# A change to a kernel

A Trainium2 kernel in Tile. Each change is traced through the code before it is run; then its result is given, and at the end why.

## The inputs

From the reference program:

~~~python
D_MODEL = 1024
BATCH = 1
SEQ = 128
DEPTH = 2
DEC_BATCH = 1
DEC_SEQ = 512
PAST_LEN = 128
GRID_W = 64
ATTN_BLOCK = 128
WINDOW = 128
SGU_CHUNK = 128
RET_CHUNK = 128
HEAD_DIM = 64
GROUP_WIDTH = D_MODEL // 4
A_HEADS = GROUP_WIDTH // HEAD_DIM
A_KV_HEADS = A_HEADS // 2
A_GROUP = A_HEADS // A_KV_HEADS
B_HEADS = 4
B_HEAD_DIM = GROUP_WIDTH // B_HEADS
C_HEADS = 4
C_HEAD_DIM = GROUP_WIDTH // C_HEADS
D_GROUPS = 4
D_GROUP_DIM = GROUP_WIDTH // D_GROUPS
POOL_WINDOWS = (2, 4, 8, 16)
D_FF = 2816
CONV_W = 3
ROPE_BASE = 10000.0
LN_EPS = 1e-5
NEG_INF = -1e30
SPLIT_SIZES = (GROUP_WIDTH, A_KV_HEADS * HEAD_DIM, A_KV_HEADS * HEAD_DIM,
               GROUP_WIDTH, GROUP_WIDTH,
               GROUP_WIDTH, GROUP_WIDTH, GROUP_WIDTH, GROUP_WIDTH, GROUP_WIDTH,
               GROUP_WIDTH)
IN_WIDTH = sum(SPLIT_SIZES)
kernel_name = "hybrid_prefix_diffusion_step"
F32 = jnp.float32
_first_inputs = setup_inputs
_narrow_inputs = setup_inputs
~~~

The reference program's inputs, by name, type and shape:

~~~text
x_prompt: float32 [1, 128, 1024]
x_sample: float32 [1, 512, 1024]
cache_attn_k: float32 [1, 2, 128, 2, 64]
cache_attn_v: float32 [1, 2, 128, 2, 64]
state_ret: float32 [1, 2, 2, 4, 64, 64]
c: float32 [1, 1024]
c_ctx: float32 [1024]
w_ada: float32 [2, 1024, 6144]
b_ada: float32 [2, 6144]
w_in: float32 [2, 1024, 2560]
w_out: float32 [2, 1024, 1024]
attn_sink: float32 [2, 4]
sgu_norm_w: float32 [2, 256]
sgu_norm_b: float32 [2, 256]
sgu_ws: float32 [2, 4, 128, 128]
sgu_bs: float32 [2, 4, 128]
ret_decay: float32 [2, 2, 4]
ret_gn_w: float32 [2, 2, 256]
pool_w: float32 [2, 4, 64, 64]
pool_scale: float32 [2, 256]
ffn_up: float32 [2, 1024, 5632]
ffn_conv_w: float32 [2, 3, 5632]
ffn_conv_b: float32 [2, 5632]
ffn_down: float32 [2, 2816, 1024]
ln_w: float32 [2, 2, 1024]
ln_b: float32 [2, 2, 1024]
~~~

## The kernel

This version passes the check below. Parts that the changes do not touch are left out, as marked.

~~~python
import math
from contextlib import ExitStack
import concourse.bass as bass
import concourse.tile as tile
from concourse import mybir
from concourse._compat import with_exitstack
F32 = mybir.dt.float32
F32R = mybir.dt.float32r
AF = mybir.ActivationFunctionType
ALU = mybir.AluOpType
AX = mybir.AxisListType
P = 128
D = 1024
KD = D // P
DEPTH = 2
NLAT = 512
DFF = 2816
KF = DFF // P
HD = 64
EPS = 1e-5
ALPHA = (2.0 * DEPTH) ** 0.25
SPLITS = (256, 128, 128, 256, 256, 256, 256, 256, 256, 256, 256)
OFFS = [sum(SPLITS[:i]) for i in range(len(SPLITS))]
O_QA, O_KA, O_VA, O_UB, O_VB, O_QC, O_KC, O_VC, O_GF, O_GB, O_PD = OFFS
POOL_WINDOWS = (2, 4, 8, 16)
W = 642
NT = 5
SPLIT_COL = 386
UW = 664
C_ID, C_BD, C_MASK, C_RELF, C_TRIF, C_RELB, C_TRIB = 0, 128, 256, 768, 896, 1024, 1152
C_IQ, C_KC, C_COS, C_SIN, C_PF = 1280, 1536, 1538, 2050, 2562
C_N = 2594
def tcol(t):
    return 0 if t == 0 else 130 + (t - 1) * P
def cond_of(t):
    return 0 if t == 0 else 1
def make_consts():
# ... lines 38 to 57 left out
    for p in range(P):
# ... lines 59 to 63 left out
        c[p, C_SIN:C_SIN + NLAT] = -s if (d % half) < 16 else s
    for g, win in enumerate(POOL_WINDOWS):
        n = P
        tt = np.arange(n)
        cnt = np.minimum(tt + win // 2, n) - np.maximum(tt - win // 2, 0)
        fac = (f32(win) / cnt.astype(f32)).astype(f32)
        rows = slice((g % 2) * HD, (g % 2) * HD + HD)
        b = C_PF + (g // 2) * 16
# ... lines 72 to 75 left out
def kernel_body(
    ctx, tc, x_prompt, x_sample, cache_k, cache_v, state_ret, c_lat, c_ctx,
    w_ada, b_ada, w_in, w_out, attn_sink, sgu_nw, sgu_nb, sgu_ws, sgu_bs, ret_decay, ret_gn_w,
    pool_w, pool_scale, ffn_up, ffn_conv_w, ffn_conv_b, ffn_down, ln_w, ln_b, consts,
    y_prompt, y_sample, new_k, new_v, new_s,
):
    nc = tc.nc
    V, S, G, T = nc.vector, nc.scalar, nc.gpsimd, nc.tensor
    load, side = nc.sync.dma_start, nc.gpsimd.dma_start
    NW, NU = 12, 23
    one = ctx.enter_context(tc.tile_pool(name="one", bufs=1))
    par = ctx.enter_context(tc.tile_pool(name="par", bufs=2))
    stg = ctx.enter_context(tc.tile_pool(name="stg", bufs=3))
    wp = ctx.enter_context(tc.tile_pool(name="wp", bufs=NW))
    up = ctx.enter_context(tc.tile_pool(name="up", bufs=NU))
    sm = ctx.enter_context(tc.tile_pool(name="sm", bufs=8))
    pp = ctx.enter_context(tc.tile_pool(name="pp", bufs=8, space=bass.MemoryType.PSUM))
    drm = ctx.enter_context(tc.tile_pool(name="drm", bufs=2, space=bass.MemoryType.DRAM))
    cnt = [0]
    def nm(p):
        cnt[0] += 1
        return f"{p}{cnt[0]}"
    def unit(shape, name="u"):
        u = up.tile([P, UW], F32, tag="u", name=nm(name))[:, 0:math.prod(shape[1:])]
        if len(shape) == 3:
            u = u.rearrange("p (a b) -> p a b", b=shape[2])
        elif len(shape) == 4:
            u = u.rearrange("p (a b c) -> p a b c", b=shape[2], c=shape[3])
        return u
    def small(n, name="s"):
        return sm.tile([P, n], F32, tag=f"s{n}", name=nm(name))
    def bank(n=512, name="m"):
        return pp.tile([P, 512], F32, tag="m", name=nm(name))[:, 0:n]
    ident = one.tile([P, P], F32, name="ident")
    bd = one.tile([P, P], F32, name="bd")
    epsb = one.tile([P, 1], F32, name="epsb")
    mhalf = one.tile([P, 4], F32, name="mhalf")
    zero = one.tile([P, 2 * KD], F32, name="zero")
    hh = one.tile([P, KD, W], F32R, name="hh")
    hl = one.tile([P, KD, W], F32R, name="hl")
    y8 = one.tile([P, KD, W], F32, name="y8")
    cs = one.tile([P, KD, 2], F32, name="cs")
    scT = one.tile([P, KD, 32], F32, name="scT")
# ... lines 119 to 125 left out
    class Cols:
        n = 2
        def __init__(self, src, c0, regroup=False):
            self.src, self.c0, self.regroup = src, c0, regroup
        def dma(self):
            self.st = stg.tile([P, KD, 256], F32, tag="st", name=nm("st"))
            load(out=self.st, in_=self.src[:, self.c0:self.c0 + 256].rearrange("(k p) c -> p k c", p=P))
        def view(self, u):
            if self.regroup:
                v = self.st.rearrange("p k (kv g d) -> p k kv g d", kv=2, g=2)[:, :, :, u, :]
                return v, (KD, P), lambda w: w.rearrange("p k (kv d) -> p k kv d", kv=2)
            return self.st[:, :, u * P:(u + 1) * P], (KD, P), None
    class Vals(Cols):
        def view(self, u):
            return self.st[:, 4 * u:4 * u + 4, :], (4, 256), None
    class Rows:
        def __init__(self, chunks):
            self.chunks, self.n = chunks, len(chunks) // 2
        def dma(self):
            self.st = stg.tile([P, 4, 512], F32, tag="st", name=nm("st"))
            for j, pieces in enumerate(self.chunks):
                for p0, p1, ap in pieces:
                    load(out=self.st[p0:p1, j, :], in_=ap)
        def view(self, u):
            return self.st[:, 2 * u:2 * u + 2, :], (2, 512), None
    class Later:
        n = 0
        def __init__(self, dma):
            self.dma = dma
    class AdaStage:
        n = 0
        def __init__(self, l, b, k):
            self.l, self.b, self.k = l, b, k
        def dma(self):
            self.st = stg.tile([P, 4, 512], F32, tag="st", name=nm("st"))
            wv = w_ada[self.l].rearrange("(p k) (j n) -> k p j n", k=KD, n=512)
            load(out=self.st, in_=wv[self.k][:, 4 * self.b:4 * self.b + 4, :])
    def split(view, shape, sub, eng):
        wh = wp.tile([P] + list(shape), F32R, tag="w", name=nm("wh"))
        wl = wp.tile([P] + list(shape), F32R, tag="w", name=nm("wl"))
        oh, of, ol = wh, wh.bitcast(F32), wl
        if sub is not None:
            oh, of, ol = sub(oh), sub(of), sub(ol)
        S.activation(out=oh, in_=view, func=AF.Copy)
        eng.tensor_tensor(out=ol, in0=view, in1=of, op=ALU.subtract)
        return wh, wl
    class Stream:
        NB = 3
        def __init__(self):
            self.stages, self.i_dma, self.i_split, self.u_split = [], 0, 0, 0
            self.ready, self.live = [], 0
            self.pool_share = self.clock = self.count = 0
        def add(self, *st):
            self.stages += st
        def start(self):
            while self.i_dma < min(self.NB, len(self.stages)):
                self._dma()
        def _dma(self):
            if self.i_dma < len(self.stages):
                st = self.stages[self.i_dma]
                st.dma()
                st.born = self.clock
                self.i_dma += 1
        def advance(self, limit=99, age=2):
            self.clock += 1
            while self.i_split < self.i_dma and limit > 0:
                st = self.stages[self.i_split]
                if isinstance(st, Later):
                    self.i_split += 1
                    self._dma()
                    continue
                if isinstance(st, AdaStage):
                    if self.clock - st.born < age:
                        break
                    ada_step(st)
                    self.i_split += 1
                    self._dma()
                    limit -= 1
                    continue
                if self.live >= NW // 2:
                    break
                self.count += 1
                eng = G if self.pool_share and self.count % self.pool_share == 0 else V
                self.ready.append(split(*st.view(self.u_split), eng))
                self.live += 1
                limit -= 1
                self.u_split += 1
                if self.u_split == st.n:
                    self.i_split += 1
                    self.u_split = 0
                    self._dma()
        def take(self):
            while not self.ready:
                self.advance(1, 0)
            return self.ready.pop(0)
        def free(self, n=1, limit=99):
            self.live -= n
            self.advance(limit)
    ws = Stream()
    class Ada:
        pass
    adas = {}
    def ada_new(l):
        a = Ada()
        a.modT = par.tile([P, 4, KD, 2], F32, tag="modT", name=nm("modT"))
        a.scratch = drm.tile([2, 2, D], F32, tag="gs", name=nm("gs"))
        adas[l] = a
    def ada_step(st):
        l, b, k = st.l, st.b, st.k
        if l not in adas:
            ada_new(l)
        a = adas[l]
        if k == 0:
            a.row = unit([P, 512], name="row")
            G.memset(a.row, 0.0)
            src = b_ada[l, 2048 * b:2048 * (b + 1)].rearrange("(j n) -> j n", n=512)
            for j in range(4):
                side(out=a.row[32 * j:32 * j + 2, :], in_=src[j].partition_broadcast(2))
            a.ps = bank(name="ada")
        for j in range(4):
            T.matmul(a.ps[32 * j:32 * j + 32, :], scT[:, k, :], st.st[:, j, :],
                     start=(k == 0), stop=(k == KD - 1), tile_position=(0, 32 * j))
        if k == KD - 1:
            V.tensor_tensor(out=a.row, in0=a.ps, in1=a.row, op=ALU.add)
            pending.append([2, lambda: ada_finish(a, b)])
    pending = []
    def flush(now=False):
        for p in list(pending):
            p[0] -= 1
            if now or p[0] <= 0:
                pending.remove(p)
                p[1]()
    def ada_finish(a, b):
        for gate, j0 in {0: [], 1: [(0, 0)], 2: [(1, 2)]}[b]:
            for jj in range(2):
                j = j0 + jj
                side(out=a.scratch[gate, :, jj * 512:(jj + 1) * 512], in_=a.row[32 * j:32 * j + 2, :])
        pt = bank(name="adaT")
        ptv = pt.rearrange("p (q j c) -> p q j c", q=4, j=4)
        for q in range(4):
            T.transpose(pt[:, q * P:(q + 1) * P], a.row[:, q * P:(q + 1) * P], ident)
        for j0, s in {0: [(0, 0), (2, 1)], 1: [(2, 2)], 2: [(0, 3)]}[b]:
            for jj in range(2):
                V.tensor_copy(out=a.modT[:, s, 4 * jj:4 * jj + 4, :], in_=ptv[:, :, j0 + jj, 0:2])
    def gate_tiles(a, gate, h):
        out = []
        for cnd in range(2):
            g = unit([P, 512], name="gate")
            side(out=g, in_=a.scratch[gate, cnd, h * 512:(h + 1) * 512].partition_broadcast(P))
            out.append(g)
        return out
    def params(l):
        rows = unit([P, P], name="prow")
        side(out=rows[0:16, :], in_=ln_w[l].rearrange("a (m p) -> (a m) p", p=P))
        side(out=rows[16:32, :], in_=ln_b[l].rearrange("a (m p) -> (a m) p", p=P))
        side(out=rows[32:34, :], in_=pool_scale[l].rearrange("(m p) -> m p", p=P))
        side(out=rows[34:38, :], in_=ret_gn_w[l].rearrange("a (m p) -> (a m) p", p=P))
        cr = unit([P, 2, P], name="crow")
        side(out=cr[0:88, 0, :], in_=ffn_conv_w[l, 0:2].rearrange("t (f p) -> (t f) p", p=P))
        side(out=cr[0:44, 1, :], in_=ffn_conv_w[l, 2].rearrange("(f p) -> f p", p=P))
        side(out=cr[44:88, 1, :], in_=ffn_conv_b[l].rearrange("(f p) -> f p", p=P))
        return rows, cr
    def params_tiles():
        return (par.tile([P, 38], F32, tag="prm", name=nm("prm")),
                par.tile([P, 4, 44], F32, tag="cwT", name=nm("cwT")))
    def params2(rc, prm, cwT):
        rows, cr = rc
        pt = bank(name="prT")
        T.transpose(pt[:, 0:38], rows[0:38, :], ident[0:38, 0:38])
        T.transpose(pt[:, 128:216], cr[0:88, 0, :], ident[0:88, 0:88])
        T.transpose(pt[:, 256:344], cr[0:88, 1, :], ident[0:88, 0:88])
        V.tensor_copy(out=prm, in_=pt[:, 0:38])
        V.tensor_copy(out=cwT[:, 0:2, :], in_=pt[:, 128:216].rearrange("p (t f) -> p t f", t=2))
        V.tensor_copy(out=cwT[:, 2:4, :], in_=pt[:, 256:344].rearrange("p (t f) -> p t f", t=2))
    def mods(a, prm_ln, which):
        sh, sc = a.modT[:, 2 * which], a.modT[:, 2 * which + 1]
        s = par.tile([P, KD, 2], F32, tag=f"ms{which}", name=nm("ms"))
        V.tensor_scalar(out=s, in0=sc, scalar1=1.0, scalar2=None, op0=ALU.add)
        if prm_ln is None:
            return s, sh
        w, bb = prm_ln
        bcol = par.tile([P, KD, 2], F32, tag=f"mb{which}", name=nm("mb"))
        V.tensor_tensor(out=bcol, in0=s, in1=bb.unsqueeze(2).to_broadcast([P, KD, 2]), op=ALU.mult)
        V.tensor_tensor(out=bcol, in0=bcol, in1=sh, op=ALU.add)
        V.tensor_tensor(out=s, in0=s, in1=w.unsqueeze(2).to_broadcast([P, KD, 2]), op=ALU.mult)
        return s, bcol
    def rstd_of(var, name="rs"):
        v = small(1, name + "v")
        V.tensor_scalar(out=v, in0=var, scalar1=EPS, scalar2=None, op0=ALU.add)
        r = small(1, name)
        G.tensor_tensor(out=r, in0=v, in1=mhalf[:, 0:1], op=ALU.pow)
        return r
    xs = {}
    res = {}
    stats = {}
    def load_res(src, h, only=None, dma=None):
        for t in range(NT) if only is None else (only,):
            x = unit([P, 512], name="xr")
            (dma or side)(out=x, in_=src(t)[:, h * 512:(h + 1) * 512])
            xs[t, h] = x
    def gated(t, ps, gates):
        tmp = unit([P, 512], name="rt")
        V.tensor_tensor(out=tmp, in0=ps, in1=gates[cond_of(t)], op=ALU.mult)
        return tmp
    def resid(t, h, ps, gates, scaled, tmp=None):
        x = xs[t, h]
        if tmp is None:
            tmp = gated(t, ps, gates)
        if scaled:
            V.tensor_tensor(out=x, in0=x, in1=tmp, op=ALU.add)
        else:
            V.scalar_tensor_tensor(out=x, in0=x, scalar=ALPHA, in1=tmp, op0=ALU.mult, op1=ALU.add)
        if h == 0:
            stats[t] = sm.tile([P, 2, 6], F32, tag="bn", name=nm("bn"))
        V.bn_stats(out=stats[t][:, h, :], in_=x)
    def moments(t):
        mv = small(2, "mv")
        V.bn_aggr(out=mv, in_=stats[t])
        v = small(1, "ve")
        V.tensor_scalar(out=v, in0=mv[:, 1:2], scalar1=EPS, scalar2=None, op0=ALU.add)
        r = small(1, "r")
        G.tensor_tensor(out=r, in0=v, in1=mhalf[:, 0:1], op=ALU.pow)
        return mv, r
    def norm(t):
        mv, r = moments(t)
        neg = small(1, "neg")
        V.tensor_scalar(out=neg, in0=mv[:, 0:1], scalar1=-1.0, scalar2=None, op0=ALU.mult)
        nb = small(1, "nb")
        G.tensor_tensor(out=nb, in0=neg, in1=r, op=ALU.mult)
        rn[t] = (r, nb)
    rn = {}
    def normalize(t):
        r, nb = rn.pop(t)
        for h in range(2):
            S.activation(out=xs[t, h], in_=xs[t, h], func=AF.Identity, scale=r, bias=nb)
    def norm_out(t, lnwb, dst):
        mv, r = moments(t)
        lw, lb = lnwb
        for h in range(2):
            x = xs.pop((t, h))
            V.scalar_tensor_tensor(out=x, in0=x, scalar=mv[:, 0:1], in1=lw[h], op0=ALU.subtract, op1=ALU.mult)
            V.scalar_tensor_tensor(out=x, in0=x, scalar=r, in1=lb[h], op0=ALU.mult, op1=ALU.add)
            load(out=dst(t)[:, h * 512:(h + 1) * 512], in_=x)
    def ln_bcast(l, i):
        out = []
        for src in (ln_w, ln_b):
            hs = []
            for h in range(2):
                u = unit([P, 512], name="lnb")
                side(out=u, in_=src[l, i, h * 512:(h + 1) * 512].partition_broadcast(P))
                hs.append(u)
            out.append(hs)
        return out
    def ln_scale(lnwb):
        for hs in lnwb:
            for u in hs:
                G.tensor_scalar(out=u, in0=u, scalar1=ALPHA, scalar2=None, op0=ALU.mult)
    def affine(t, h, lnwb, dst):
        lw, lb = lnwb
        x = xs.pop((t, h))
        G.tensor_tensor(out=x, in0=x, in1=lw[h], op=ALU.mult)
        G.tensor_tensor(out=x, in0=x, in1=lb[h], op=ALU.add)
        side(out=dst[t][:, h * 512:(h + 1) * 512], in_=x)
    def to_h(t, sb):
        s, b = sb
        c = cond_of(t)
        c0 = tcol(t)
        pts = []
        for half in range(2):
            pt = bank(name="hT")
            for q in range(4):
                T.transpose(pt[:, q * P:(q + 1) * P], xs[t, half][:, q * P:(q + 1) * P], ident)
            pts.append(pt)
        h32 = [unit([P, 4, P], name="h32") for _ in range(2)]
        for half in range(2):
# ... lines 401 to 407 left out
                    S.activation(out=dst, in_=src, func=AF.Identity, scale=s[:, m, c:c + 1], bias=b[:, m, c:c + 1])
            if half == 0:
                S.activation(out=hh[:, 0:4, c0:c0 + P], in_=h32[0], func=AF.Copy)
        V.tensor_tensor(out=hl[:, 0:4, c0:c0 + P], in0=h32[0], in1=hhf[:, 0:4, c0:c0 + P], op=ALU.subtract)
        V.tensor_copy(out=hh[:, 4:8, c0:c0 + P], in_=h32[1])
        V.tensor_tensor(out=hl[:, 4:8, c0:c0 + P], in0=h32[1], in1=hhf[:, 4:8, c0:c0 + P], op=ALU.subtract)
    GA, GB = (0, SPLIT_COL), (SPLIT_COL, W)
    def fm_mms(us, lo, hi):
        pss = [bank(hi - lo, name="fm") for _ in us]
        for k in range(KD):
            for (wh, wl), ps in zip(us, pss):
                T.matmul(ps, wh[:, k, :], hh[:, k, lo:hi], start=(k == 0), stop=False)
                T.matmul(ps, wl[:, k, :], hh[:, k, lo:hi], start=False, stop=False)
                T.matmul(ps, wh[:, k, :], hl[:, k, lo:hi], start=False, stop=(k == KD - 1))
        return pss
    def fm_mm(u, lo, hi):
        return fm_mms([u], lo, hi)[0]
    class Mix:
        pass
    def attn_setup(m, l):
# ... lines 428 to 433 left out
        m.sink = par.tile([P, 4], F32, tag="sink", name=nm("sink"))
# ... lines 435 to 439 left out
    def attn_setup2(m):
        pt = bank(P, name="ckT")
        T.transpose(pt, m.ck, ident)
        V.tensor_copy(out=m.ckT, in_=pt)
    def ret_setup(m, l):
# ... lines 445 to 448 left out
        dec = par.tile([P, 8], F32, tag="dec", name=nm("dec"))
        side(out=dec, in_=ret_decay[l].rearrange("a h -> (a h)").partition_broadcast(P))
        s0s = []
        for d in range(2):
            s0 = sm.tile([P, 2, HD], F32, tag="S", name=nm("S"), bufs=10)
            side(out=s0, in_=state_ret[0, l, d].rearrange("(p a) d e -> (a d) p e", a=2))
            s0s.append(s0)
        yield
        ab = small(8, "ab")
        V.tensor_scalar(out=ab, in0=dec, scalar1=-1.0, scalar2=None, op0=ALU.mult)
        V.tensor_tensor(out=ab, in0=ab, in1=dec, op=ALU.min)
        tt = small(8, "tt")
        S.activation(out=tt, in_=ab, func=AF.Exp)
# ... lines 462 to 474 left out
        lgb = par.tile([P, 8], F32, tag="lgb", name=nm("lgb"))
        V.tensor_scalar(out=lgb, in0=dec, scalar1=0.0, scalar2=None, op0=ALU.min)
        V.tensor_tensor(out=lgb, in0=lgb, in1=acc, op=ALU.subtract)
        lgp = par.tile([P, 4], F32, tag="lgp", name=nm("lgp"))
# ... lines 479 to 481 left out
        m.st = [{}, {}]
# ... lines 483 to 506 left out
        m.cd = par.tile([P, 4], F32, tag="cd", name=nm("cd"))
        S.activation(out=m.cd, in_=lgp, func=AF.Exp, scale=float(P))
        m.kd = par.tile([P, 8], F32, tag="kd", name=nm("kd"))
# ... lines 510 to 528 left out
    def pool_setup(m, l):
        m.pw = par.tile([P, 2, HD], F32, tag="pw", name=nm("pw"))
        side(out=m.pw, in_=pool_w[l].rearrange("(t a) c d -> (a c) t d", a=2))
        m.pf = par.tile([P, 2, 2, 8], F32, tag="pf", name=nm("pf"))
        side(out=m.pf, in_=consts[:, C_PF:C_PF + 32].rearrange("p (t e c) -> p t e c", t=2, e=2))
    SWAP = [(i + 16) % 32 for i in range(32)]
    def rope(m, raw):
        sw = unit([P, NLAT], name="sw")
        V.stream_shuffle(out=sw, in_=raw[:, 130:W], mask=SWAP)
        V.tensor_tensor(out=sw, in0=sw, in1=m.sin, op=ALU.mult)
        G.tensor_tensor(out=raw[:, 130:W], in0=raw[:, 130:W], in1=m.cos, op=ALU.mult)
        V.tensor_tensor(out=raw[:, 130:W], in0=raw[:, 130:W], in1=sw, op=ALU.add)
# ... lines 541 to 554 left out
    def attn_block(m, t):
        c0 = tcol(t)
# ... lines 557 to 565 left out
        for kv in range(2):
            r0 = kv * HD
            for g in range(2):
# ... lines 569 to 572 left out
                while i < nb:
                    kind, bt = blocks[i]
                    w = 2 if kind == "k" and t > 0 and i + 1 < nb and blocks[i + 1] == ("k", bt + 1) else 1
                    rhs = m.ckT[r0:r0 + HD, :] if kind == "c" else m.k[r0:r0 + HD, tcol(bt):tcol(bt) + w * P]
                    T.matmul(ps[:, i * P:(i + w) * P], q, rhs, start=True, stop=True, tile_position=(r0, 0))
                    i += w
                Pt = unit([P, n], name="P")
# ... lines 580 to 582 left out
                else:
                    V.tensor_tensor_reduce(out=Pt, in0=ps, in1=m.mask[:, moff:moff + n], scale=1.0, scalar=-3.0e38,
                                           op0=ALU.add, op1=ALU.max, accum_out=mx[:, h:h + 1])
                Ps.append(Pt)
            if kv == 0:
                yield
# ... lines 589 to 604 left out
        for kv in range(2):
            yield
            for b0 in range(0, nb, 2):
                bs_ = list(range(b0, min(b0 + 2, nb)))
                pt = bank(len(bs_) * 256, name="PT")
                for i, b in enumerate(bs_):
                    for g in range(2):
                        T.transpose(pt[:, (2 * i + g) * P:(2 * i + g + 1) * P],
                                    Ps[kv * 2 + g][:, b * P:(b + 1) * P], ident)
                PT = unit([P, len(bs_) * 256], name="PTs")
# ... lines 615 to 620 left out
        yield
        po = bank(256, name="po")
        for b in range(nb):
            kind, bt = blocks[b]
            for kv in range(2):
                vv = (m.cv if kind == "c" else m.v[:, bt, :])[:, kv * HD:(kv + 1) * HD]
                T.matmul(po[kv * HD:(kv + 1) * HD, :], vv, PTs[kv, b],
                         start=(b == 0), stop=(b == nb - 1), tile_position=(0, kv * HD))
        S.activation(out=y8[:, 0:2, c0:c0 + P], in_=po.rearrange("p (g q) -> p g q", g=2), func=AF.Copy)
    def tm_mm(t, units):
        ps = bank(256, name="tm")
        c0 = tcol(t)
        for k in range(KD):
            wh, wl = units[k // 4]
            T.matmul(ps, hh[:, k, c0:c0 + P], wh[:, k % 4, :], start=(k == 0), stop=False)
            T.matmul(ps, hh[:, k, c0:c0 + P], wl[:, k % 4, :], start=False, stop=False)
            T.matmul(ps, hl[:, k, c0:c0 + P], wh[:, k % 4, :], start=False, stop=(k == KD - 1))
        return ps
    def vb_out(m, t, ps):
        bn = sm.tile([P, 6], F32, tag="bn1", name=nm("bn1"))
        V.bn_stats(out=bn, in_=ps)
# ... lines 642 to 668 left out
    def sgu(m):
        for t0, n in ((0, 1), (1, 4)):
            for p in range(2):
                ps = bank(n * P, name="sg")
                for i in range(n):
                    for a in range(2):
                        h = 2 * p + a
                        T.matmul(ps[a * HD:(a + 1) * HD, i * P:(i + 1) * P], m.vn[t0 + i][:, h * HD:(h + 1) * HD],
                                 m.wsT[:, h, :], start=True, stop=True, tile_position=(0, a * HD))
                c0 = tcol(t0)
                V.tensor_tensor(out=y8[:, 2 + p, c0:c0 + n * P].rearrange("p (n i) -> p n i", n=n),
                                in0=ps.rearrange("p (n i) -> p n i", n=n),
                                in1=m.bs[:, p:p + 1, :].to_broadcast([P, n, P]), op=ALU.add)
    def sgu_gate(p, ps, lo, hi):
        for a, b in ((lo, min(hi, P)), (max(lo, 130), hi)):
            if a < b:
                V.tensor_tensor(out=y8[:, 2 + p, a:b], in0=ps[:, a - lo:b - lo], in1=y8[:, 2 + p, a:b], op=ALU.mult)
    def ret_step(m, d, t, kv):
        s1 = sm.tile([P, 2, HD], F32, tag="S", name=nm("S"), bufs=10)
        for p in range(2):
            V.scalar_tensor_tensor(out=s1[:, p, :], in0=m.st[d][t][:, p, :],
                                   scalar=m.cd[:, d * 2 + p:d * 2 + p + 1],
                                   in1=kv[:, p, :], op0=ALU.mult, op1=ALU.add)
        return s1
    def ret_states(m, l):
        kvp = {}
        prev = None
        def products(t, kt, dirs):
# ... lines 697 to 715 left out
            elif t > 1:
                kk = sm.tile([P, 2, HD], F32, tag="S", name=nm("KV"), bufs=10)
# ... lines 718 to 738 left out
        c0 = tcol(t)
# ... lines 740 to 776 left out
        on = unit([P, 2, 2, P], name="on")
# ... lines 778 to 790 left out
    def pool_in(ps_a, ps_b):
        x = unit([P, 664], name="px")
        for a, b in ((0, 8), (136, 144), (656, 664)):
            G.memset(x[:, a:b], 0.0)
        S.activation(out=x[:, 8:136], in_=ps_a[:, 0:P], func=AF.Copy)
        S.activation(out=x[:, 144:400], in_=ps_a[:, 130:386], func=AF.Copy)
        S.activation(out=x[:, 400:656], in_=ps_b, func=AF.Copy)
        return x
    def pool_mix(m, prm, pt, x):
        n = 664
        lo, hi = 1, n
        s = unit([P, n], name="p2")
        G.tensor_tensor(out=s[:, 1:n], in0=x[:, 0:n - 1], in1=x[:, 1:n], op=ALU.add)
        levels = {2: s}
        for w, sh in ((4, 1), (8, 2), (16, 4)):
            if w > POOL_WINDOWS[2 * pt + 1]:
                break
            lo, hi = lo + sh, hi - sh
            s2 = unit([P, n], name=f"p{w}")
            prev = levels[w // 2]
            G.tensor_tensor(out=s2[:, lo:hi], in0=prev[:, lo - sh:hi - sh], in1=prev[:, lo + sh:hi + sh], op=ALU.add)
            levels[w] = s2
        y = unit([P, n], name="py")
# ... lines 814 to 824 left out
        yield
        while m.scored < NT:
            yield
        for c, k, yo in ((8, P, 0), (144, NLAT, 130)):
            ps = bank(k, name="pp")
            for a in range(2):
                r = slice(a * HD, (a + 1) * HD)
                T.matmul(ps[r, :], m.pw[r, pt, :], y[r, c:c + k], start=True, stop=True,
                         tile_position=(a * HD, a * HD))
            S.activation(out=y8[:, 6 + pt, yo:yo + k], in_=ps, func=AF.Copy, scale=prm[:, 32 + pt:33 + pt])
    lanes, late = [], []
    def lane(*gens):
        lanes.append(list(gens))
    def tick():
        flush()
        if late:
            late.pop(0)()
        for ln in list(lanes):
            while ln:
                try:
                    next(ln[0])
                    break
                except StopIteration:
                    ln.pop(0)
                    if ln:
                        continue
                    break
            if not ln:
                lanes.remove(ln)
    def mixers(l, m, prm):
# ... lines 855 to 857 left out
        raws = [y8[:, 0, :], y8[:, 1, :], unit([P, W], name="k"), unit([P, W], name="v")]
        us = [ws.take(), ws.take()]
        pss = fm_mms(us, *GA)
        for i in range(4):
            if i > 1:
                us.append(ws.take())
                pss.append(fm_mm(us[i], *GA))
            S.activation(out=raws[i][:, 0:SPLIT_COL], in_=pss[i], func=AF.Copy)
            yield "start"
            ws.advance()
        attn_setup2(m)
        lane(ret_setup(m, l))
        for i in range(4):
            ps = fm_mm(us[i], *GB)
            S.activation(out=raws[i][:, SPLIT_COL:W], in_=ps, func=AF.Copy)
            if i < 3:
# ... lines 874 to 877 left out
        def keep(o):
            u = ws.take()
            ps = fm_mm(u, *GA)
            S.activation(out=o[:, 0:SPLIT_COL], in_=ps, func=AF.Copy)
            tick()
            ps = fm_mm(u, *GB)
            V.tensor_copy(out=o[:, SPLIT_COL:W], in_=ps)
            ws.free()
            tick()
            return o
        def vals(fn):
            u2 = [ws.take(), ws.take()]
            for t in range(NT):
                fn(m, t, tm_mm(t, u2))
                if t == NT - 1:
                    ws.free(2)
                tick()
        m.kc = [y8[:, 6, :], y8[:, 7, :]]
        u = ws.take()
        ps = fm_mm(u, *GA)
        S.activation(out=m.kc[0][:, 0:SPLIT_COL], in_=ps, func=AF.Copy)
        tick()
        ps = fm_mm(u, *GB)
# ... lines 901 to 906 left out
        ps = fm_mm(u, *GA)
# ... lines 908 to 910 left out
        ps = fm_mm(u, *GB)
# ... lines 912 to 950 left out
        for p in range(2):
            sgu_gate(p, pa[p], *GA)
        while lanes:
            tick()
        y_split(0)
# ... lines 956 to 961 left out
    def y_split(t):
        c = slice(tcol(t), tcol(t) + P)
        S.activation(out=hh[:, :, c], in_=y8[:, :, c], func=AF.Copy)
        V.tensor_tensor(out=hl[:, :, c], in0=y8[:, :, c], in1=hhf[:, :, c], op=ALU.subtract)
    def conv_a(cwT, f, ps):
        n = SPLIT_COL
        o = unit([P, W], name="cv")
        S.activation(out=o[:, 0:n], in_=ps, func=AF.Identity, scale=cwT[:, 1, f:f + 1], bias=cwT[:, 3, f:f + 1])
        V.scalar_tensor_tensor(out=o[:, 1:n], in0=ps[:, 0:n - 1], scalar=cwT[:, 0, f:f + 1], in1=o[:, 1:n],
                               op0=ALU.mult, op1=ALU.add)
        V.scalar_tensor_tensor(out=o[:, 0:n - 1], in0=ps[:, 1:n], scalar=cwT[:, 2, f:f + 1], in1=o[:, 0:n - 1],
                               op0=ALU.mult, op1=ALU.add)
        bnd = small(1, "bnd")
        V.tensor_scalar(out=bnd, in0=ps[:, n - 1:n], scalar1=cwT[:, 0, f:f + 1], scalar2=cwT[:, 3, f:f + 1],
                        op0=ALU.mult, op1=ALU.add)
        return o, bnd
    def conv_b(cwT, f, ps, o, bnd):
        n = W - SPLIT_COL
        ob = o[:, SPLIT_COL:W]
        S.activation(out=ob[:, 1:n], in_=ps[:, 1:n], func=AF.Identity, scale=cwT[:, 1, f:f + 1], bias=cwT[:, 3, f:f + 1])
        V.scalar_tensor_tensor(out=ob[:, 0:1], in0=ps[:, 0:1], scalar=cwT[:, 1, f:f + 1], in1=bnd,
                               op0=ALU.mult, op1=ALU.add)
        V.scalar_tensor_tensor(out=ob[:, 1:n], in0=ps[:, 0:n - 1], scalar=cwT[:, 0, f:f + 1], in1=ob[:, 1:n],
                               op0=ALU.mult, op1=ALU.add)
        V.scalar_tensor_tensor(out=o[:, SPLIT_COL - 1:W - 1], in0=ps, scalar=cwT[:, 2, f:f + 1],
                               in1=o[:, SPLIT_COL - 1:W - 1], op0=ALU.mult, op1=ALU.add)
    def wout_chunk(l, k, h):
        c = slice(h * 512, h * 512 + 512)
        if k >= 2:
            return [(0, P, w_out[l, k * P:(k + 1) * P, c])]
        return [(kv * HD, kv * HD + HD, w_out[l, kv * P + k * HD:kv * P + (k + 1) * HD, c]) for kv in range(2)]
    for k in range(KD):
        ws.add(AdaStage(0, 0, k))
    def x_rest():
        for t in (3, 4):
            load_res(x_in, 0, t, load)
            load_res(x_in, 1, t, load)
    for l in range(DEPTH):
        win = w_in[l]
        fill = [AdaStage(0, b, k) for b in (1, 2) for k in range(KD)] if l == 0 else []
        for st, n in ((Cols(win, O_QA, True), 0), (Cols(win, O_KA), 0), (Cols(win, O_KC), 0), (Vals(win, O_VC), 1),
                      (Cols(win, O_QC), 2), (Cols(win, O_GF), 2), (Cols(win, O_GB), 3), (Cols(win, O_PD), 3),
                      (Vals(win, O_VB), 3), (Cols(win, O_UB), 2)):
            ws.add(st)
            if l == 0 and st.c0 == O_KA:
                ws.add(Later(x_rest))
            ws.add(*fill[:n])
            fill = fill[n:]
        for h in range(2):
            for k0 in (0, 4):
                ws.add(Rows([wout_chunk(l, k, h) for k in range(k0, k0 + 4)]))
        fill = [AdaStage(l + 1, b, k) for b in range(3) for k in range(KD)] if l + 1 < DEPTH else []
        for fp in range(KF // 2):
            ws.add(Cols(ffn_up[l], fp * 256), *fill[:1])
            ws.add(Cols(ffn_up[l], DFF + fp * 256), *fill[1:2 if fp else 3])
            fill = fill[2 if fp else 3:]
        ws.add(*fill)
        for h in range(2):
            for k0 in range(0, KF, 4):
                ws.add(Rows([[(0, P, ffn_down[l, k * P:(k + 1) * P, h * 512:h * 512 + 512])]
                             for k in range(k0, min(k0 + 4, KF))]))
    def x_in(t):
        return x_prompt[0] if t == 0 else x_sample[0, (t - 1) * P:t * P, :]
    def y_out(t):
        return y_prompt[0] if t == 0 else y_sample[0, (t - 1) * P:t * P, :]
    def x_fm(t):
        for h in range(2):
            pt = bank(name="xT")
            for q in range(4):
                T.transpose(pt[:, q * P:(q + 1) * P], xs[t, h][:, q * P:(q + 1) * P], ident)
            dst = y8[:, 4 * h:4 * h + 4, tcol(t):tcol(t) + P]
            if h == 0:
                V.tensor_copy(out=dst, in_=pt.rearrange("p (q c) -> p q c", q=4))
            else:
                S.activation(out=dst, in_=pt.rearrange("p (q c) -> p q c", q=4), func=AF.Copy)
    def h_first(segs, between=None):
        prev = None
        for k in list(range(KD)) + [None]:
            if k is not None:
                for c, a, b in segs:
                    sc_, sh_ = sb[0][:, k, c:c + 1], sb[1][:, k, c:c + 1]
                    S.activation(out=hh[:, k, a:b], in_=y8[:, k, a:b], func=AF.Identity, scale=sc_, bias=sh_)
                    (V, G)[k % 2].tensor_scalar(out=y8[:, k, a:b], in0=y8[:, k, a:b], scalar1=sc_, scalar2=sh_,
                                                op0=ALU.mult, op1=ALU.add)
            if prev is not None:
                for c, a, b in segs:
                    V.tensor_tensor(out=hl[:, prev, a:b], in0=y8[:, prev, a:b], in1=hhf[:, prev, a:b],
                                    op=ALU.subtract)
            prev = k
            if between:
                between(k)
    load(out=cs[:, :, 0], in_=c_ctx.rearrange("(p k) -> p k", k=KD))
    load(out=cs[:, :, 1], in_=c_lat[0].rearrange("(p k) -> p k", k=KD))
    side(out=ident, in_=consts[:, C_ID:C_ID + P])
    for t in range(3):
        load_res(x_in, 0, t, load)
        load_res(x_in, 1, t, load)
    ws.start()
    S.activation(out=scT[:, :, 0:2], in_=cs, func=AF.Silu)
    for t in range(3):
        ws.advance(1, 0)
        x_fm(t)
    ws.advance(KD - 3, 0)
    rc = params(0)
    flush(True)
    sb = mods(adas[0], None, 0)
    ws.advance(1)
    h_first(((0, 0, P), (1, 130, SPLIT_COL)), lambda k: ws.advance(1) if k in (3, 7) else None)
    prm, cwT = params_tiles()
    late += [lambda: (x_fm(3), x_fm(4)), lambda: h_first(((1, SPLIT_COL, W),)), lambda: params2(rc, prm, cwT)]
    side(out=bd, in_=consts[:, C_BD:C_BD + P])
    for l in range(DEPTH):
        m = Mix()
        for i, _ in enumerate(mixers(l, m, prm)):
            if i and late:
                late.pop(0)()
        xd = drm.tile([NT, P, D], F32, tag="xd", name=nm("xd"))
        src = x_in if l == 0 else (lambda t, x=xd_prev: x[t])
        gates = [gate_tiles(adas[l], 0, 0)]
        load_res(src, 0)
        gates.append(gate_tiles(adas[l], 0, 1))
        load_res(src, 1)
        lnb = ln_bcast(l, 0)
        for h in range(2):
            if h == 1:
                sf = mods(adas[l], (prm[:, 0:8], prm[:, 16:24]), 1)
                ln_scale(lnb)
            us = [ws.take() for _ in range(4)]
            for t in range(NT):
                c0 = tcol(t)
                if h == 0 and 0 < t < NT - 1:
                    y_split(t + 1)
                ps = bank(name="wo")
                for k in range(KD):
                    wh, wl = us[k // 2]
                    T.matmul(ps, hh[:, k, c0:c0 + P], wh[:, k % 2, :], start=(k == 0), stop=False)
                    T.matmul(ps, hh[:, k, c0:c0 + P], wl[:, k % 2, :], start=False, stop=False)
                    T.matmul(ps, hl[:, k, c0:c0 + P], wh[:, k % 2, :], start=False, stop=(k == KD - 1))
                    if h == 0 and t == NT - 1 and k % 2 == 1:
                        ws.free()
                    if h == 1 and k == 1:
                        if t > 1:
                            to_h(t - 2, sf)
# ... lines 1105 to 1113 left out
        LAG = 3
        act, outs, queue = [], {}, []
        nu = 2 * KF
        order = []
        for fp in range(KF // 2):
            order += [(0, 2 * fp), (0, 2 * fp + 1), (1, 2 * fp), (1, 2 * fp + 1)]
        def act_split(k, a, b):
            S.activation(out=hh[:, k % KD, a:b], in_=act[k][:, a:b], func=AF.Copy)
            V.tensor_tensor(out=hl[:, k % KD, a:b], in0=act[k][:, a:b], in1=hhf[:, k % KD, a:b], op=ALU.subtract)
        def finish_b(item, then=None):
# ... lines 1124 to 1129 left out
            if br == 1:
                a, g = outs.pop((0, f)), outs.pop((1, f))
                S.activation(out=a, in_=a, func=AF.Silu)
                dst = y8[:, f - KF + KD, :] if f >= KF - KD else unit([P, W], name="act")
                G.tensor_tensor(out=dst, in0=a, in1=g, op=ALU.mult)
                act.append(dst)
            ws.free()
            flush()
        for i, (br, f) in enumerate(order):
            u = ws.take()
            ps = fm_mm(u, *GA)
            for _ in range(0 if i == 0 else 1 if i < 3 else 2):
                if late:
                    late.pop(0)()
            o, bnd = conv_a(cwT, br * KF + f, ps)
            queue.append(((br, f), u, o, bnd))
            if len(queue) > LAG:
                finish_b(queue.pop(0))
        EARLY = 4
        def early_rest():
            for j in range(EARLY):
                act_split(j, SPLIT_COL, W)
        for j in range(EARLY):
            act_split(j, 0, P)
            act_split(j, 130, SPLIT_COL)
            if queue:
                finish_b(queue.pop(0), early_rest if len(queue) == 0 else None)
        nxt = l + 1 < DEPTH
        gates = gate_tiles(adas[l], 1, 0)
        load_res(lambda t: xd[t], 0)
        if nxt:
            rc = params(l + 1)
            sb = mods(adas[l + 1], (prm[:, 8:16], prm[:, 24:32]), 0)
        xd_prev = drm.tile([NT, P, D], F32, tag="xd", name=nm("xd"))
        TAIL, FIRST = 8, 2
        steps = [(h, k) for h in range(2) for k in range(KF)]
        def prep(i):
            if i < len(steps):
                k = steps[i][1]
                act_split(k, 0, P)
                act_split(k, 130, W)
        AHEAD, done = 6, EARLY
        us = {}
        def dmm(ps, t, k):
            c0 = tcol(t)
            wh, wl = us[k // 2]
            s_ = k % KD
            T.matmul(ps, hh[:, s_, c0:c0 + P], wh[:, k % 2, :], start=(k == 0), stop=False)
            T.matmul(ps, hh[:, s_, c0:c0 + P], wl[:, k % 2, :], start=False, stop=False)
            T.matmul(ps, hl[:, s_, c0:c0 + P], wh[:, k % 2, :], start=False, stop=(k == KF - 1))
        for h in range(2):
            pss = [bank(name="dn") for _ in range(NT)]
            us = {}
            cut = KF if h == 0 else KF - TAIL
            for k in range(KF):
                if k % 2 == 0:
                    us[k // 2] = ws.take()
                if k >= cut or k < FIRST - 1:
                    continue
                if k == FIRST - 1:
                    for ts in (range(3), range(3, NT)):
# ... lines 1191 to 1193 left out
                else:
                    for t in range(NT):
                        dmm(pss[t], t, k)
                if h == 0 and k == KF - 1:
                    tmps = [gated(t, pss[t], gates) for t in range(2)] + [None] * 3
                if k % 2 == 1:
                    ws.free()
                while done < min(len(steps), h * KF + k + 1 + AHEAD):
                    prep(done)
                    done += 1
                if h == 1 and owed:
                    owed.pop(0)()
                if h == 1 and k == 7 and nxt:
                    prm2, cwT2 = params_tiles()
                    params2(rc, prm2, cwT2)
                if h == 1 and k == 9:
                    gates = gate_tiles(adas[l], 1, 1)
                    load_res(lambda t, x=xd: x[t], 1)
                if h == 1 and k == 11:
                    lnb = ln_bcast(l, 1)
                if h == 1 and k == cut - 1 and nxt:
                    ln_scale(lnb)
            while h == 1 and done < len(steps):
                prep(done)
                done += 1
            if h == 0:
                owed = [lambda t=t, ps=pss[t], g=gates, x=tmps[t]: resid(t, 0, ps, g, True, x) for t in range(NT)]
                owed.pop(0)()
                owed.pop(0)()
# ... lines 1223 to 1242 left out
_INS = ['x_prompt', 'x_sample', 'cache_attn_k', 'cache_attn_v', 'state_ret', 'c', 'c_ctx',
# ... lines 1244 to 1246 left out
_OUTS = [(1, P, D), (1, NLAT, D), (1, DEPTH, P, 2, HD), (1, DEPTH, P, 2, HD), (1, DEPTH, 2, 4, HD, HD)]
def kernel(**inputs):
# ... lines 1249 to 1256 left out
    for name, a in feeds:
        a = _np.ascontiguousarray(a)
        arrays[f"in_{name}_dram"] = a
        args.append(nc.dram_tensor(f"in_{name}_dram", a.shape, _mybir.dt.from_np(a.dtype), kind="ExternalInput").ap())
    for i, shape in enumerate(_OUTS):
        args.append(nc.dram_tensor(f"out_{i}_dram", shape, F32, kind="ExternalOutput").ap())
# ... lines 1263 to 1267 left out
~~~

## The check

Each version is built for the chip and then run in the instruction-level simulator with its race detector on. The run must end, and the outputs must be finite and agree with the reference within bounds. A version can fail by a data race, a semaphore race, a deadlock, NaN or inf, wrong values, a read of memory that it has not written, or a refusal by the build. The simulator fills memory that was never written with NaN and refuses most reads of bytes that still belong to an earlier tile. Tile gives a tile its slot at its first write; tiles of one tag take their slots in the order in which the code first writes them, while other ready work may be reordered; a deadlock over slots is found when the kernel is built. The race detector takes semaphore waits and drains, with what follows from them, as order. Queue order serves between TensorE's matmuls and transposes, except in the row-tile case below; on another engine it does not order a compute instruction's write after an earlier compute instruction's read, whatever the distance. It also counts as data races, when nothing orders them, two engines on one PSUM bank and 32-partition quadrant, reads included; two matmuls from different row tiles of one tiling mode into one bank and quadrant; and two Pool instructions in which different Q7 cores both read or both write the same 16 partitions, the cores being counted from each operand's start partition. A wait on an engine's compute instruction covers its earlier compute instructions. Most reads of SBUF or PSUM bytes last written under another tensor's name are refused, padding included.

## Change 1, to the kernel above

~~~diff
--- before.py
+++ after.py
@@ -85,7 +85,7 @@
     NW, NU = 12, 23
     one = ctx.enter_context(tc.tile_pool(name="one", bufs=1))
     par = ctx.enter_context(tc.tile_pool(name="par", bufs=2))
-    stg = ctx.enter_context(tc.tile_pool(name="stg", bufs=3))
+    stg = ctx.enter_context(tc.tile_pool(name="stg", bufs=2))
     wp = ctx.enter_context(tc.tile_pool(name="wp", bufs=NW))
     up = ctx.enter_context(tc.tile_pool(name="up", bufs=NU))
     sm = ctx.enter_context(tc.tile_pool(name="sm", bufs=8))
@@ -149,7 +149,6 @@
         def view(self, u):
             return self.st[:, 2 * u:2 * u + 2, :], (2, 512), None
     class Later:
-        n = 0
         def __init__(self, dma):
             self.dma = dma
     class AdaStage:
@@ -157,7 +156,8 @@
         def __init__(self, l, b, k):
             self.l, self.b, self.k = l, b, k
         def dma(self):
-            self.st = stg.tile([P, 4, 512], F32, tag="st", name=nm("st"))
+            tag = "ad" if (self.l, self.b) != (0, 0) or self.k % 3 == 0 else "st"
+            self.st = stg.tile([P, 4, 512], F32, tag=tag, name=nm("st"), bufs=1 if tag == "ad" else 2)
             wv = w_ada[self.l].rearrange("(p k) (j n) -> k p j n", k=KD, n=512)
             load(out=self.st, in_=wv[self.k][:, 4 * self.b:4 * self.b + 4, :])
     def split(view, shape, sub, eng):
@@ -169,41 +169,24 @@
         S.activation(out=oh, in_=view, func=AF.Copy)
         eng.tensor_tensor(out=ol, in0=view, in1=of, op=ALU.subtract)
         return wh, wl
+    pe = [0]
     class Stream:
-        NB = 3
         def __init__(self):
-            self.stages, self.i_dma, self.i_split, self.u_split = [], 0, 0, 0
+            self.stages, self.there, self.u_split = [], [], 0
             self.ready, self.live = [], 0
-            self.pool_share = self.clock = self.count = 0
+            self.pool_share = self.count = 0
         def add(self, *st):
             self.stages += st
-        def start(self):
-            while self.i_dma < min(self.NB, len(self.stages)):
-                self._dma()
-        def _dma(self):
-            if self.i_dma < len(self.stages):
-                st = self.stages[self.i_dma]
+        def dma(self):
+            while self.stages and isinstance(self.stages[0], Later):
+                self.stages.pop(0).dma()
+            if self.stages:
+                st = self.stages.pop(0)
                 st.dma()
-                st.born = self.clock
-                self.i_dma += 1
-        def advance(self, limit=99, age=2):
-            self.clock += 1
-            while self.i_split < self.i_dma and limit > 0:
-                st = self.stages[self.i_split]
-                if isinstance(st, Later):
-                    self.i_split += 1
-                    self._dma()
-                    continue
-                if isinstance(st, AdaStage):
-                    if self.clock - st.born < age:
-                        break
-                    ada_step(st)
-                    self.i_split += 1
-                    self._dma()
-                    limit -= 1
-                    continue
-                if self.live >= NW // 2:
-                    break
+                self.there.append(st)
+        def advance(self, limit=99):
+            while self.there and limit > 0 and self.live < NW // 2:
+                st = self.there[0]
                 self.count += 1
                 eng = G if self.pool_share and self.count % self.pool_share == 0 else V
                 self.ready.append(split(*st.view(self.u_split), eng))
@@ -211,17 +194,35 @@
                 limit -= 1
                 self.u_split += 1
                 if self.u_split == st.n:
-                    self.i_split += 1
+                    self.there.pop(0)
                     self.u_split = 0
-                    self._dma()
+                    self.dma()
         def take(self):
             while not self.ready:
-                self.advance(1, 0)
+                self.advance(1)
             return self.ready.pop(0)
         def free(self, n=1, limit=99):
             self.live -= n
             self.advance(limit)
-    ws = Stream()
+            ap.pump()
+    class AdaPump:
+        AGE, REST = 14000, 6000
+        def __init__(self):
+            self.stages, self.cur, self.mark = [], None, 0
+        def pump(self, now=False):
+            if self.cur is not None:
+                if now or pe[0] - self.mark >= self.AGE:
+                    ada_step(self.cur)
+                    self.cur, self.mark = None, pe[0]
+            elif self.stages and (now or pe[0] - self.mark >= self.REST):
+                self.cur, self.mark = self.stages.pop(0), pe[0]
+                self.cur.dma()
+        def until(self, l, b):
+            while (self.stages and (self.stages[0].l, self.stages[0].b) <= (l, b)) or \
+                    (self.cur is not None and (self.cur.l, self.cur.b) <= (l, b)):
+                self.pump(True)
+            flush(True)
+    ws, ap = Stream(), AdaPump()
     class Ada:
         pass
     adas = {}
@@ -236,12 +237,13 @@
             ada_new(l)
         a = adas[l]
         if k == 0:
+            a.ps = bank(name="ada")
+        if k == KD - 3:
             a.row = unit([P, 512], name="row")
             G.memset(a.row, 0.0)
             src = b_ada[l, 2048 * b:2048 * (b + 1)].rearrange("(j n) -> j n", n=512)
             for j in range(4):
                 side(out=a.row[32 * j:32 * j + 2, :], in_=src[j].partition_broadcast(2))
-            a.ps = bank(name="ada")
         for j in range(4):
             T.matmul(a.ps[32 * j:32 * j + 32, :], scT[:, k, :], st.st[:, j, :],
                      start=(k == 0), stop=(k == KD - 1), tile_position=(0, 32 * j))
@@ -414,6 +416,7 @@
     GA, GB = (0, SPLIT_COL), (SPLIT_COL, W)
     def fm_mms(us, lo, hi):
         pss = [bank(hi - lo, name="fm") for _ in us]
+        pe[0] += len(us) * 3 * KD * (hi - lo)
         for k in range(KD):
             for (wh, wl), ps in zip(us, pss):
                 T.matmul(ps, wh[:, k, :], hh[:, k, lo:hi], start=(k == 0), stop=False)
@@ -629,6 +632,7 @@
         S.activation(out=y8[:, 0:2, c0:c0 + P], in_=po.rearrange("p (g q) -> p g q", g=2), func=AF.Copy)
     def tm_mm(t, units):
         ps = bank(256, name="tm")
+        pe[0] += 3 * KD * 256
         c0 = tcol(t)
         for k in range(KD):
             wh, wl = units[k // 4]
@@ -837,6 +841,7 @@
         lanes.append(list(gens))
     def tick():
         flush()
+        ap.pump()
         if late:
             late.pop(0)()
         for ln in list(lanes):
@@ -990,36 +995,28 @@
         if k >= 2:
             return [(0, P, w_out[l, k * P:(k + 1) * P, c])]
         return [(kv * HD, kv * HD + HD, w_out[l, kv * P + k * HD:kv * P + (k + 1) * HD, c]) for kv in range(2)]
-    for k in range(KD):
-        ws.add(AdaStage(0, 0, k))
     def x_rest():
         for t in (3, 4):
             load_res(x_in, 0, t, load)
             load_res(x_in, 1, t, load)
     for l in range(DEPTH):
         win = w_in[l]
-        fill = [AdaStage(0, b, k) for b in (1, 2) for k in range(KD)] if l == 0 else []
-        for st, n in ((Cols(win, O_QA, True), 0), (Cols(win, O_KA), 0), (Cols(win, O_KC), 0), (Vals(win, O_VC), 1),
-                      (Cols(win, O_QC), 2), (Cols(win, O_GF), 2), (Cols(win, O_GB), 3), (Cols(win, O_PD), 3),
-                      (Vals(win, O_VB), 3), (Cols(win, O_UB), 2)):
-            ws.add(st)
-            if l == 0 and st.c0 == O_KA:
-                ws.add(Later(x_rest))
-            ws.add(*fill[:n])
-            fill = fill[n:]
+        ws.add(Cols(win, O_QA, True), Cols(win, O_KA))
+        if l == 0:
+            ws.add(Later(x_rest))
+        ws.add(Cols(win, O_KC), Vals(win, O_VC), Cols(win, O_QC), Cols(win, O_GF), Cols(win, O_GB),
+               Cols(win, O_PD), Vals(win, O_VB), Cols(win, O_UB))
         for h in range(2):
             for k0 in (0, 4):
                 ws.add(Rows([wout_chunk(l, k, h) for k in range(k0, k0 + 4)]))
-        fill = [AdaStage(l + 1, b, k) for b in range(3) for k in range(KD)] if l + 1 < DEPTH else []
         for fp in range(KF // 2):
-            ws.add(Cols(ffn_up[l], fp * 256), *fill[:1])
-            ws.add(Cols(ffn_up[l], DFF + fp * 256), *fill[1:2 if fp else 3])
-            fill = fill[2 if fp else 3:]
-        ws.add(*fill)
+            ws.add(Cols(ffn_up[l], fp * 256), Cols(ffn_up[l], DFF + fp * 256))
         for h in range(2):
             for k0 in range(0, KF, 4):
                 ws.add(Rows([[(0, P, ffn_down[l, k * P:(k + 1) * P, h * 512:h * 512 + 512])]
                              for k in range(k0, min(k0 + 4, KF))]))
+        for b in range(3):
+            ap.stages += [AdaStage(l, b, k) for k in range(KD)]
     def x_in(t):
         return x_prompt[0] if t == 0 else x_sample[0, (t - 1) * P:t * P, :]
     def y_out(t):
@@ -1056,12 +1053,18 @@
     for t in range(3):
         load_res(x_in, 0, t, load)
         load_res(x_in, 1, t, load)
-    ws.start()
+    first, ap.stages = ap.stages[:KD], ap.stages[KD:]
+    for st in first[:3]:
+        st.dma()
     S.activation(out=scT[:, :, 0:2], in_=cs, func=AF.Silu)
-    for t in range(3):
-        ws.advance(1, 0)
-        x_fm(t)
-    ws.advance(KD - 3, 0)
+    for k in range(KD):
+        ada_step(first[k])
+        if k < KD - 3:
+            first[k + 3].dma()
+        elif k % 3:
+            ws.dma()
+        if k < 3:
+            x_fm(k)
     rc = params(0)
     flush(True)
     sb = mods(adas[0], None, 0)
@@ -1077,6 +1080,7 @@
                 late.pop(0)()
         xd = drm.tile([NT, P, D], F32, tag="xd", name=nm("xd"))
         src = x_in if l == 0 else (lambda t, x=xd_prev: x[t])
+        ap.until(l, 1)
         gates = [gate_tiles(adas[l], 0, 0)]
         load_res(src, 0)
         gates.append(gate_tiles(adas[l], 0, 1))
@@ -1084,6 +1088,7 @@
         lnb = ln_bcast(l, 0)
         for h in range(2):
             if h == 1:
+                ap.until(l, 2)
                 sf = mods(adas[l], (prm[:, 0:8], prm[:, 16:24]), 1)
                 ln_scale(lnb)
             us = [ws.take() for _ in range(4)]
@@ -1159,6 +1164,7 @@
         load_res(lambda t: xd[t], 0)
         if nxt:
             rc = params(l + 1)
+            ap.until(l + 1, 2)
             sb = mods(adas[l + 1], (prm[:, 8:16], prm[:, 24:32]), 0)
         xd_prev = drm.tile([NT, P, D], F32, tag="xd", name=nm("xd"))
         TAIL, FIRST = 8, 2
~~~

### Trace

1. The diff, hunk by hunk.
- `stg` bufs 3 to 2.
- `Later.n` removed.
- `AdaStage.dma` picks tag "ad" (bufs 1) or "st" (bufs 2).
- `Stream` rewritten with a `there` list. New `AdaPump`, clocked by `pe[0]` and called from `free`.
- `ada_step`: `a.ps` (PSUM tag "m", 8 slots) is taken at k=0. `a.row` (tag "u", 23 slots) moves to k=5.
- `fm_mms` and `tm_mm` add to `pe[0]`. `tick` calls `ap.pump()`.
- Ada stages leave `ws` for `ap.stages`.
- The prologue is rewritten.
- `ap.until` is added at three places.

2. Space. Before: three "st" slots of 8×256×4 = 8192 bytes, 24576 in all. After: 2×8192 + 1×8192 = 24576. No growth. All "st" tiles get bufs 2, by the pool default or explicitly.

3. Prologue slots. For (0,0), k = 0, 3, 6 take "ad" and k = 1, 2, 4, 5, 7 take "st".
- The initial loads k0, k1, k2 fill all three slots.
- Each `first[k + 3].dma()` follows `ada_step(first[k])`. k3 reuses k0's slot, k4 takes k1's, k5 takes k2's, k6 takes k3's, k7 takes k4's.
- k=5: 5%3 = 2, so `ws.dma()` loads QA into k5's slot.
- k=6: no load.
- k=7: `ws.dma()` loads KA into k7's slot.
- Every reuse comes after the last reader in the code, so no cycle forms.
- `there` holds two stages. `self.dma()` runs only after `self.there.pop(0)`, so at most two "st" tiles are live.
- `Later(x_rest)` now fires after QA's second split, when KC is fetched, still before the late `x_fm(3)`, which needs `i` ≥ 1.

4. `a.row` at k=5. All 128 partitions are written. Is the previous b's row overwritten before its `ada_finish` reads it? `ada_finish(a, b)` reads `a.row` late, two flushes after k=7. The rebinding comes at the next b's k=5, at least 11 pumps later, and `tick` and `finish_b` each flush. It closes by a wide margin.

5. The "ad" slot in the pump. `self.cur.dma()` runs only when `cur is None`, that is after `ada_step` has read the previous tile. One slot suffices.

6. Pump pace. One stage needs REST + AGE = 20000 units of `pe`, and a pump does one action per call.
- One unit over GA and GB costs 24×386 + 24×256 = 15408.
- Mixers: eight `Cols` stages × 2 units × 15408 = 246528, plus 2×5×6144 = 61440, which gives 307968.
- FFN up: 44 × 15408 = 677952.
- The w_out and down-projection matmuls add nothing to `pe`.
- Layer 0 mixers: at most 15 cycles, fewer where pumps are sparse. The first four GA matmuls see only `ws.advance()`, which does not pump. (0,1) needs 8 cycles.

7. After the layer 0 mixers. `ap.until(0, 1)` finishes (0,1) and flushes before `gate_tiles` reads `scratch[0]`. If (0,2) has begun, `a.ps` stays open through h=0, with one bank held against "wo" banks that are freed one by one. `ap.until(0, 2)` finishes it before `mods(..., 1)` reads `modT[:, 2]` and `modT[:, 3]`. The gate 1 scratch is written in the same `ada_finish`.

8. Layer 1 ada during the layer 0 FFN. There are 24 stages. `finish_b` calls `ws.free()` once per unit, so pumps fall about 15408 apart. With 15408 ≥ 14000 and ≥ 6000, each pump acts: load, step, load, step. About 44 pumps give about 22 stages. `ap.until(l + 1, 2)` forces the rest before `mods(adas[1], ..., 0)` and before `pss = [bank(name="dn") ...]`. So no ada bank is open while five "dn" banks are held. In layer 1 `ap.stages` is empty, and `until(1, 1)` and `until(1, 2)` only flush.

9. Does `until` overrun the "u" tag? `ap.until(1, 2)` stands where "u" is crowded.
- `act` holds 14 unit tiles (f = 0..13; f ≥ 14 goes to `y8`), and `prep` reads them again for h=1.
- `gate_tiles(adas[l], 1, 0)` takes 2, `load_res(..., 0)` takes 5, `params(l + 1)` takes 2.
- 14 + 2 + 5 + 2 = 23 = NU. The tag is full at this line.
- A live `a.row` would be the 24th tile.

10. Is `a.row` of (1,2) live there? It is first written at stage 22 of 24 (k=5) and released only after the four transposes in `ada_finish`. Its release needs k=7 (stage 24) and the flush.
- Pumps available: in the loop, `finish_b` runs from i=3 to 43, which is 41 pumps. The EARLY loop adds 3 with only 6144 each.
- The w_out h=1 frees (in left-out lines) add no `pe`. One load of (1,0,0) may occur there, since REST needs a `pe` gain of 6000 after the forced step. That gain is 0, so it does not occur.
- First pump at i=3: load. The 41 pumps give 20 steps and the load of stage 21.
- In the EARLY loop the gains are 6144, 12288 and 18432 after that load. The third pump steps stage 21 (k=4).
- Stages 22 to 24 are therefore left to `until`. The first write of `a.row`, `G.memset`, comes in code after `params(l + 1)`.

11. Which of the 23 tiles can release before that memset?
- `act[0..13]`: last read in h=1 `prep`.
- Gates: read in `gated` after h=0.
- `xs[t, 0]`: read later still.
- `prow` and `crow`: read by `params2` at h=1, k=7.
- All of these follow the down matmuls on TensorE.
- The row's readers are the `V.tensor_tensor` at k=7 and the transposes, written before those matmuls.
- `gated` takes 2 more units at h=0, k=21, which would be 25 in the passing code. That disagrees with NU=23, so the count in step 9 needs a check.

12. Resolving the count. `steps` covers both h, and `prep(i)` reads `act[k]` again. `done` reaches h·22 + k + 7 = 28 only after the `tmps` line. At `tmps`, `done` is 27, so steps 22..26 have re-read `act[0..4]` for the last time, and five units are free. The passing code fits: 23 at `params`, lower at `tmps`. The count of 23 stands, and NU = 23 matches it exactly.

13. Can Tile reorder its way out? The row needs a slot that frees at the earliest at h=0, k=16, when `prep(22)` reads `act[0]`.
- The down matmuls do not read the row. `sb` is needed only at the tail's `to_h`.
- The later "u" tiles (`tmps`) wait behind the row's first write, which can occur once `act[0]` frees.
- Tag "m" keeps first-write order. "adaT" is written in code before the five "dn" banks. Its first write is `T.transpose(pt[...], a.row[...], ident)`, which needs the row.
- The "dn" banks therefore wait on "adaT". "adaT" waits on a "u" slot. That slot waits on `prep(22)`, which overwrites `hh[:, 6]` after the dn matmuls of k=14 have read it. This is a cycle.
- A pace error of one stage does not help. A row written earlier still lives until k=7 in `until`, so `crow` would be the 24th tile. `crow` could wait in that case, because the row's transposes would run, and the cycle would open. The finding rests on the count in step 10.

14. Weighing. No race, unwritten read or space fault was found. The slot cycle of step 13 would be found at build, ahead of any run. Its doubt lies in the left-out part of `finish_b` and the w_out tail, which could shift the pace by a stage. The forecast is a deadlock over slots.

Verdict before the run: it deadlocks (chance of passing: 25 in 100).

### Result

The version deadlocked.

~~~text
DeadlockException: Deadlock detected!
Tile wh903_6522 (needed by I-6524, InstActivation from kernel.py::169) is waiting for a slot of tag 'w' of pool 'wp' (bufs=12); all of that tag's slots are held by wh853_6135, wh860_6203, wh867_6276, wh871_6315, wh875_6359, wh878_6406, wl854_6136, wl861_6204, wl868_6277, wl872_6316, wl876_6360, wl879_6407.
Tile row891_6448 (needed by I-6449, InstMemset from kernel.py::243) is waiting for a slot of tag 'u' of pool 'up' (bufs=23); all of that tag's slots are held by act581_3584, act589_3659, act611_3874, act619_3943, act641_4152, act649_4221, act672_4436, act680_4505, act704_4725, act712_4794, act734_5003, act742_5072, act764_5281, act772_5350, crow889_6442, gate881_6423, gate882_6425, prow888_6437, xr883_6427, xr884_6429, xr885_6431, xr886_6433, xr887_6435.
Tile st907_6580 (needed by I-6581, InstDMACopy from kernel.py::148) is waiting for a slot of tag 'st' of pool 'stg' (bufs=2); all of that tag's slots are held by st873_6319, st880_6410.
If the tiles on a line above must be live at the same time, raise bufs= for their tag or give some of them another tag.
  line 1269, in kernel: with _tile.TileContext(nc) as tc, tc.manual_schedule():
~~~

## Trying a fix

Steps 9 to 13 found this: `row891` is the 24th unit, wanted at `G.memset` from `ap.until(l + 1, 2)`, while 14 `act`, 2 `gate`, 5 `xr`, `prow888` and `crow889` hold tag 'u'. The row must finish before the nine later units are claimed.

~~~diff
--- before.py
+++ after.py
@@ -1161,9 +1161,10 @@
                 finish_b(queue.pop(0), early_rest if len(queue) == 0 else None)
         nxt = l + 1 < DEPTH
+        if nxt:
+            ap.until(l + 1, 2)
         gates = gate_tiles(adas[l], 1, 0)
         load_res(lambda t: xd[t], 0)
         if nxt:
             rc = params(l + 1)
-            ap.until(l + 1, 2)
             sb = mods(adas[l + 1], (prm[:, 8:16], prm[:, 24:32]), 0)
         xd_prev = drm.tile([NT, P, D], F32, tag="xd", name=nm("xd"))
~~~

At the new place only the 14 `act` tiles must stay, so the row makes 15. Its transposes and scratch stores come before the gates, and it is released without any down matmul; "adaT" also precedes the "dn" banks. The nine later units then bring the count to 23, as before. The risk is a second fault hidden behind this one, in the down projection or layer 1, where no ada stage remains. Chance of passing: 85 in 100.

The patched version passed the check.

The pass confirms that forcing the ada stages before the nine later units cures the fault; the patched version was not run on a chip. "The row must finish before the nine later units are claimed" is too strong: 14 + 2 + 5 + 1 = 22, so swapping `ap.until(l + 1, 2)` with `rc = params(l + 1)` is another place to mend, not run. The pump stays; the gate and residual loads now stand behind the forced stages in code.

## Why change 1 failed

The rule, from the code and the message: a tile needs a free slot of its tag at its first write, and forced work must find that slot before the tag fills with tiles whose last readers wait for it. In the original kernel the ada stages stood in `ws` ahead of the `ffn_down` stages and the row was taken at k=0, likely long before the units for the down projection filled the tag.

On a chip. The build stops while the instructions are being ordered, so no program exists and nothing reaches a chip.

The trace in hindsight. Step 9 decided it, with step 10, which placed the row's first write after `params`; the message's tile names settle the doubt about pace.

Step 12 holds. Step 11 leaves out a reader of the row: for b=2, `ada_finish` also stores `a.row` to `a.scratch` with `side`. It also dates the gates' first read too late, since `tmps` calls `gated` inside h=0, at k=21. Step 13 is false in at least two places. First, `prep(22)` takes `k = steps[22][1]` = 0, so it overwrites `hh[:, 0]` after the dn matmuls of k=16 have read it, not `hh[:, 6]` after those of k=14. It still waits on dn matmuls, so the cycle stands. Second, "A pace error of one stage does not help" contradicts the end of its own paragraph: a row first written before the nine later units needs no further unit for its transposes, so `crow` could wait for a slot and the cycle would open.

The pump count of step 10 rested on left-out lines of `finish_b` and the w_out tail. The link through "adaT" in step 13 is not named by the message and stays likely; the pass of the patched version fits it but does not test it alone.

To carry over. When a change moves a tile's first write, or forces deferred work at a new point such as `ap.until`, count the live tiles of that tag at that point against `bufs`. If the tag is full, check whether any holder can be released without waiting for the new tile's first write or for work behind it, its readers included.
